# A change to a kernel

A Trainium2 kernel in raw Bass. Each change is traced through the code before it is run; then its result is given, and at the end why.

## The inputs

From the reference program:

~~~python
D_MODEL = 1024
BATCH = 1
SEQ = 512
DEPTH = 1
DEC_BATCH = 8
DEC_SEQ = 4
PAST_LEN = 4096
PAGE_SIZE = 128
W_POOL = D_MODEL // 2
POOL_WINDOWS = (2, 4, 8, 16)
N_POOL_GROUPS = len(POOL_WINDOWS)
POOL_GC = W_POOL // N_POOL_GROUPS
POOL_HIST = max(POOL_WINDOWS) - 1
W_SGU = D_MODEL // 2
SGU_HEADS = 4
SGU_HC = W_SGU // SGU_HEADS
CHUNK = 128
W_CONV = D_MODEL // 2
CONV_WIDTH = 31
CONV_HIST = CONV_WIDTH - 1
N_BRANCH = 3
IN_COLS = W_POOL + 2 * W_SGU + 2 * W_CONV + N_BRANCH * D_MODEL
N_GROUPS = 4
EXPERTS_PER_GROUP = 8
N_EXPERTS = N_GROUPS * EXPERTS_PER_GROUP
TOP_K_INNER = 2
D_EXPERT = D_MODEL // 2
MOE_BLOCK = 128
EPS = 1e-6
kernel_name = 'hybrid_pool_sgu_conv_hmoe_step'
_drawn_inputs = setup_inputs
def setup_inputs(seed: int = 0) -> dict:
    key = jax.random.key(seed)
    ks = jax.random.split(key, 32)
    f32 = jnp.float32
    def nrm(k, shape, scale):
        return jax.random.normal(k, shape, f32) * scale
    L = DEPTH
    return {
        'x_prompt': nrm(ks[0], (BATCH, SEQ, D_MODEL), 1.0),
        'x_sample': nrm(ks[1], (DEC_BATCH, DEC_SEQ, D_MODEL), 1.0),
        'state_pool': nrm(ks[2], (L, DEC_BATCH, POOL_HIST, W_POOL), 1.0),
        'state_conv': nrm(ks[3], (L, DEC_BATCH, CONV_HIST, W_CONV), 0.5),
        'mix_norm_g': 1.0 + nrm(ks[4], (L, D_MODEL), 0.05),
        'w_in': nrm(ks[5], (L, D_MODEL, IN_COLS), D_MODEL ** -0.5),
        'pool_w': nrm(ks[6], (L, N_POOL_GROUPS, POOL_GC, POOL_GC), POOL_GC ** -0.5),
        'pool_scale': 1.0 + nrm(ks[7], (L, W_POOL), 0.1),
        'sgu_norm_g': 1.0 + nrm(ks[8], (L, W_SGU), 0.05),
        'sgu_norm_b': nrm(ks[9], (L, W_SGU), 0.02),
        'sgu_w': nrm(ks[10], (L, SGU_HEADS, CHUNK, CHUNK), CHUNK ** -0.5),
        'sgu_b': 1.0 + nrm(ks[11], (L, SGU_HEADS, CHUNK), 0.1),
        'conv_w': nrm(ks[12], (L, CONV_WIDTH, W_CONV), CONV_WIDTH ** -0.5),
        'conv_b': nrm(ks[13], (L, W_CONV), 0.02),
        'conv_norm_g': 1.0 + nrm(ks[14], (L, W_CONV), 0.05),
        'conv_norm_b': nrm(ks[15], (L, W_CONV), 0.02),
        'w_branch_pool': nrm(ks[16], (L, W_POOL, D_MODEL), W_POOL ** -0.5),
        'w_branch_sgu': nrm(ks[17], (L, W_SGU, D_MODEL), W_SGU ** -0.5),
        'w_branch_conv': nrm(ks[18], (L, W_CONV, D_MODEL), W_CONV ** -0.5),
        'w_out': nrm(ks[19], (L, D_MODEL, D_MODEL), D_MODEL ** -0.5),
        'ffn_norm_g': 1.0 + nrm(ks[20], (L, D_MODEL), 0.05),
        'w_group': nrm(ks[21], (L, D_MODEL, N_GROUPS), D_MODEL ** -0.5),
        'b_group': nrm(ks[22], (L, N_GROUPS), 0.01),
        'w_router': nrm(ks[23], (L, D_MODEL, N_EXPERTS), D_MODEL ** -0.5),
        'b_router': nrm(ks[24], (L, N_EXPERTS), 0.01),
        'w_gate_e': nrm(ks[25], (L, N_EXPERTS, D_MODEL, D_EXPERT), D_MODEL ** -0.5),
        'w_up_e': nrm(ks[26], (L, N_EXPERTS, D_MODEL, D_EXPERT), D_MODEL ** -0.5),
        'w_down_e': nrm(ks[27], (L, N_EXPERTS, D_EXPERT, D_MODEL), D_EXPERT ** -0.5),
        'final_norm_g': 1.0 + nrm(ks[28], (D_MODEL,), 0.05),
    }
def setup_inputs(seed=0):
    import zlib
    import numpy as np
    out = dict(_drawn_inputs(seed))
    spreads = {}
    factors = {'b_router': 4.28}
    for name, (base, spread) in spreads.items():
        noise = np.random.default_rng([zlib.crc32(name.encode()), seed]).standard_normal(out[name].shape)
        drawn = base * np.exp(spread * noise) if base else spread * noise
        out[name] = __import__('jax').numpy.asarray(drawn.astype(out[name].dtype))
    for name, factor in factors.items():
        out[name] = (out[name] * factor).astype(out[name].dtype)
    return out
~~~

## The kernel

This version passes the check below. Parts that the changes do not touch are left out, as marked.

~~~python
from contextlib import ExitStack
import concourse.bass as bass
import concourse.mybir as mybir
import numpy as np
from concourse.alu_op_type import AluOpType as ALU
F32 = mybir.dt.float32
F32R = mybir.dt.float32r
I32 = mybir.dt.int32
ACT = mybir.ActivationFunctionType
AX = mybir.AxisListType.X
P = 128
D = 1024
KD = D // P
W = 512
KW = W // P
SEQ = 512
NSEQ, STEP = 8, 4
NS = NSEQ * STEP
T = SEQ + NS
HT = T // 2
NCH = SEQ // P + 1
PH, CH = 15, 30
TAPS = 31
WINDOWS = (2, 4, 8, 16)
NG, EPG, NE = 4, 8, 32
DE = 512
CAP = 64
MAXB = T // CAP
NOVF = (2 * T - 1) // CAP
NBLK = NE + NOVF
EPS = 1e-6
OFF = 8192.0
PEXT = PH + SEQ + NSEQ * (PH + STEP)
CEXT = CH + SEQ + NSEQ * (CH + STEP)
IN_COLS = W * 5 + 3 * D
def chunk_rows(c):
    return P if c < NCH - 1 else NS
def _columns(parts):
    at, out = 0, {}
    for name, n in parts:
        out[name] = slice(at, at + n)
        at += n
    return out, at
CONST, NCONST = _columns([
    ("ident", P), ("causal", P), ("before", P), ("ones", P), ("blocks", NS),
    ("expert", NE), ("group_of", NE), ("group", NG), ("place", P), ("block", NBLK), ("token2", NCH),
    ("valid", NCH), ("half", 1), ("steps", MAXB), ("further", NOVF), ("count", NG * 16), ("pad", 1),
])
def shape_constants():
# ... lines 50 to 60 left out
    c[:, CONST["place"]] = p % CAP
    c[:, CONST["block"]] = np.arange(NBLK)
    token = np.arange(NCH)[None, :] * P + p[:, None]
    c[:, CONST["token2"]] = 2 * token
# ... lines 65 to 71 left out
def build(nc, d, out):
    ctx = ExitStack()
    with ctx:
        program(nc, d, out, ctx)
def program(nc, d, out, ctx):
    def sb(name, shape, dt=F32):
        return ctx.enter_context(nc.sbuf_tensor(name, shape, dt))
    def next_place():
        return (nc.sbuf_base + 31) // 32 * 32
    def over(name, shape, dt, tensor_at, first=0):
        return nc.alloc_sbuf_tensor_at(name, shape, dt, offset=tensor_at + 4 * first)
    def sem(name):
        return ctx.enter_context(nc.semaphore(name))
    ctx.enter_context(nc.allow_non_contiguous_dma(reason="block-diagonal corner of the SGU weights"))
    gu0_at = next_place()
    gu0 = sb("gu0", [P, 2, KD, DE])
    ring = sb("ring", [P, 4 * D])
    slot1_at = next_place()
    slot1 = sb("slot1", [P, 12 * D])
    xx_at = next_place()
    xx = sb("xx", [P, 2 * KD * T])
    xh = sb("xh", [P, NCH * D])
    ybr_at = next_place()
    ybr = sb("ybr", [P, 3, KW, T])
    mid_at = next_place()
    mid = sb("mid", [P, 4736])
    cst = sb("cst", [P, NCONST])
    bias_rows = sb("bias_rows", [P, KW, P])
    pool_w = sb("pool_w", [P, KW, P])
    param = sb("param", [P, 160])
    row_a = sb("row_a", [P, T])
    router = sb("router", [P, KD, NG + NE])
    router_b = sb("router_b", [P, NG + NE])
    stat = sb("stat", [P, 112])
    gate_of = sb("gate_of", [P, 2, NCH])
    gidx = sb("gidx", [P, NBLK], I32)
    sidx = sb("sidx", [P, NBLK], I32)
    idx_now = sb("idx_now", [P, 4], I32)
    ovf = sb("ovf", [P, NOVF + 1], I32)
    ps = ctx.enter_context(nc.psum_tensor("ps", [P, 8, 512], F32))
    w_high = [over(f"w_high{s}", [P, KD, 256], F32R, gu0_at, s * 2 * D) for s in range(2)]
    w_low = [over(f"w_low{s}", [P, KD, 256], F32R, gu0_at, (2 + s) * 2 * D) for s in range(2)]
    x_high = over("x_high", [P, KD, T], F32R, xx_at)
    x_low = over("x_low", [P, KD, T], F32R, xx_at, KD * T)
    y_high = [over(f"y_high{b}", [P, KW, T], F32R, slot1_at, q * KW * T) for b, q in enumerate((2, 0, 1))]
    y_low = [over(f"y_low{b}", [P, KW, T], F32R, ybr_at, b * KW * T) for b in range(3)]
    m_high = over("m_high", [P, KD, T], F32R, slot1_at, 12 * D - KD * T)
    m_low = over("m_low", [P, KD, T], F32R, mid_at)
    wring = [ring[:, s * 2 * D:(s + 1) * 2 * D].rearrange("p (k n) -> p k n", k=KD) for s in range(2)]
    gu = [gu0[:], slot1[:, 0:8 * D].rearrange("p (m k f) -> p m k f", m=2, k=KD)]
    dn = [x.rearrange("p (k n) -> p k n", n=D) for x in (ring[:], slot1[:, 8 * D:12 * D])]
    proj = slot1[:, 0:16 * T].rearrange("p (q t) -> p q t", t=T)
    cext = slot1[:, 16 * T:16 * T + KW * CEXT].rearrange("p (q t) -> p q t", t=CEXT)
    step_w = slot1[0:NS, 16 * T + KW * CEXT:][:, 0:KW * NS].rearrange("p (h s) -> p h s", s=NS)
    states = slot1[:, KW * T:KW * T + 4 * W].rearrange("p (q t) -> p q t", t=W)
    x = xh[:].rearrange("p (c n) -> p c n", n=D)
    squares = proj[:, 3 * KW:4 * KW]
    gates = xh[:, 0:4 * T].rearrange("p (q t) -> p q t", t=T)
    tmp = [xh[:, 4 * T + i * PEXT:][:, 0:PEXT] for i in range(2)]
    pool_hist = xh[:, 4 * T + 2 * PEXT:][:, 0:KW * NSEQ * PH].rearrange("p (q t) -> p q t", t=NSEQ * PH)
    xT = xx[:, 0:KD * T].rearrange("p (k t) -> p k t", t=T)
    late_rows = xx[:, KD * T:]
    ffn_row, final_row = (late_rows[:, i * D:(i + 1) * D] for i in range(2))
    pool_d = mid[:, 0:KW * T].rearrange("p (q t) -> p q t", t=T)
    vn = mid[:, KW * T:KW * T + NCH * W].rearrange("p (c n) -> p c n", n=W)
    merged = mid[:, 0:KD * T].rearrange("p (q t) -> p q t", t=T)
    conv_rows = mid[:, 0:2 * W].rearrange("p (a n) -> p a n", n=W)
    pool_rows = mid[:, 2 * W:3 * W]
    sgu_w_rows = mid[:, 3 * W:4 * W].rearrange("p (h s) -> p h s", s=P)
    param_rows = mid[:, 4 * W:4 * W + 2 * P].rearrange("p (a n) -> p a n", n=P)
    junk = mid[:, 4 * W + 2 * P:4 * W + 2 * P + D]
    ya, yb, yc = (ybr[:, n] for n in range(3))
    sgu_rows = ybr[:, 1].rearrange("p q t -> p (q t)")[:, 0:2 * W].rearrange("p (a n) -> p a n", n=W)
    wsT = ybr[:, 1, KW - 1, 0:KW * P].rearrange("p (h t) -> p h t", t=P)
    flat_y = ybr[:].rearrange("p a q t -> p (a q t)")
    xn2 = flat_y[:, 0:NCH * D].rearrange("p (c n) -> p c n", n=D)
    at = [0]
    def scratch(*shape):
        n = int(np.prod(shape))
        v = mid[:, at[0]:at[0] + n]
        at[0] += n
        assert at[0] <= 4736
        if len(shape) == 2:
            v = v.rearrange("p (a b) -> p a b", b=shape[1])
        return v
    flat_x = xx[:, 0:KD * T]
    xg = [flat_x[:, s * 512:(s + 1) * 512] for s in range(2)]
    yo = [flat_x[:, 1024 + s * 512:][:, 0:512] for s in range(2)]
    hid = [flat_x[:, 2048 + s * 256:][:, 0:256] for s in range(2)]
    hT = [flat_x[:, 2560 + s * 256:][:, 0:256].rearrange("p (c m) -> p c m", c=2) for s in range(2)]
    sig = [flat_x[:, 3072 + s * 256:][:, 0:256] for s in range(2)]
    xgT = [flat_y[:, 5120 + s * 512:][:, 0:512].rearrange("p (c m) -> p c m", c=4) for s in range(2)]
    const = {k: cst[:, v] for k, v in CONST.items()}
    ident = const["ident"]
    MG, PSC, CB, CG, CNB, TAP = 0, 8, 12, 16, 20, 24
    xn2_dram = nc.dram_tensor("xn2_rows", (T, D), F32, kind="Internal").ap()
    y_dram = nc.dram_tensor("expert_rows", (T * 2 * 2, W), F32, kind="Internal").ap()
    def slot(r):
        return ps[:, 2 * r:2 * r + 2, 0:HT]
    def slot_flat(r, n=T):
        return ps[:, 2 * r:2 * r + 2, :].rearrange("p b n -> p (b n)")[:, 0:n]
    def halves(v):
        return v.rearrange("p (b n) -> p b n", b=2)
    def y_place(c):
        if c < 4:
            return gu0[:].rearrange("p m k f -> p (m k f)")[:, c * 2 * D:(c + 1) * 2 * D]
        return slot1[:, 0:2 * D]
    def halves_at(t, q):
        return t[:, bass.ds(q, 1)].rearrange("p a (b n) -> p (a b) n", b=2)
    logits = scratch(NCH, NG + NE)
    group_exp = scratch(NCH, NG)
    cand = scratch(NCH, NE)
    masked = scratch(NCH, NE)
    one_hot = [scratch(NCH, NE) for _ in range(2)]
    chosen_mask = scratch(NCH, NE)
    rank = scratch(NCH, NE)
    before_chunk = scratch(NCH + 1, NE)
    small = scratch(40, NCH)
    pair_exp = small[:, 0]
    at_place = [scratch(NCH, P) for _ in range(2)]
    in_block = [late_rows[:, 2 * D + i * NCH * 2 * NBLK:][:, 0:NCH * 2 * NBLK].rearrange("p (c n) -> p c n", c=NCH)
                for i in range(2)]
    junk_h = bias_rows[:].rearrange("p h t -> p (h t)")
    further = scratch(4, NE)
    compare = scratch(NE, MAXB)
    compare_e = scratch(NOVF, NE)
    at_further = scratch(1, NOVF)[:, 0]
    cand_b = scratch(NCH, NBLK)
    by_step = scratch(NCH, MAXB)
    x_loaded = sem("x_loaded")
# ... lines 202 to 204 left out
    late_loaded = sem("late_loaded")
    norm_rows_loaded = sem("norm_rows_loaded")
    high_ready = sem("high_ready")
    low_ready = sem("low_ready")
# ... lines 209 to 212 left out
    product = sem("product")
# ... lines 214 to 243 left out
    xn2_done = sem("xn2_done")
    xn2_stored = sem("xn2_stored")
    logits_in = sem("logits_in")
    exp_in = sem("exp_in")
    exp_done = sem("exp_done")
    chosen = sem("chosen")
    tables_in = sem("tables_in")
    routed = sem("routed")
    states_stored = sem("states_stored")
    outs_stored = sem("outs_stored")
    gu_loaded = [sem(f"gu_loaded{s}") for s in range(2)]
    dn_loaded = [sem(f"dn_loaded{s}") for s in range(2)]
    xg_loaded = [sem(f"xg_loaded{s}") for s in range(2)]
    waits_met = sem("waits_met")
    scattered = [sem(f"scattered{s}") for s in range(2)]
    xg_turned = sem("xg_turned")
    xgT_ready = sem("xgT_ready")
    gu_done = sem("gu_done")
    sig_ready = sem("sig_ready")
    hid_ready = sem("hid_ready")
    hid_turned = sem("hid_turned")
    hT_ready = sem("hT_ready")
    dn_done = sem("dn_done")
    yo_ready = sem("yo_ready")
    gather_idx = [sem(f"gather_idx{s}") for s in range(2)]
# ... lines 269 to 276 left out
    N_SETUP = 12
    A_SETUP, D_SETUP = KD + 2, KD + 2
    N_PROJ, A_PROJ = N_SETUP + 16, A_SETUP + 16
    N_V, A_V = N_PROJ + NCH, A_PROJ + NCH
    N_G0, A_G0 = N_V + 4, A_V + 4
    N_S, A_S, D_S = N_G0 + 11, A_G0 + 2 + KW, D_SETUP + 5 + KW
    NJ = D // (2 * P)
    N_D1, A_D1, D_D1 = N_S + 8 * (NJ - 1), A_S + 4 * (NJ - 1), D_S + 4 * (NJ - 1)
    N_D2, D_D2 = N_D1 + 6, D_D1 + 6
    N_B, A_B, D_B = N_D2 + 16, A_D1 + 8, D_D2 + 8
    N_O, D_O = N_B + 2 * NCH, D_B + 2 * NCH
    N_T, A_T, D_T = N_O + KD, A_B + KD // 2, D_O + KD // 2
    N_L, D_L = N_T + 1, D_T + 1
    w_in = d["w_in"][0]
    proj_cols = [3 * W, 3 * W + 256, 4 * W, 4 * W + 256, 0, 256, W, W + 256, 2 * W, 2 * W + 256]
    def gate_pair(b, j):
        return w_in[:, 5 * W + b * D + j * 256:][:, 0:256]
    def branch_pair(b, j):
        return d[("w_branch_pool", "w_branch_sgu", "w_branch_conv")[b]][0][:, j * 256:(j + 1) * 256]
# ... lines 296 to 304 left out
    FIRST_OUT = len(pairs) - 4
    LATE_TAPS = 3
    EARLY_TAPS = TAPS - LATE_TAPS * (NJ - 1)
    def expert_gu(m, e):
        w = d["w_gate_e" if m == 0 else "w_up_e"][0]
        return w[bass.ds(e, 1)].rearrange("e (h p c) f -> p (e h) (c f)", h=2, c=4)
    def expert_dn(e):
        return d["w_down_e"][0][bass.ds(e, 1)].rearrange("e (h p c) n -> p (e h) (c n)", h=2, c=2)
    @block.sync
    def _(sp):
# ... lines 315 to 318 left out
        for first, name in ((MG, "mix_norm_g"), (PSC, "pool_scale"), (CB, "conv_b"), (CG, "conv_norm_g"), (CNB, "conv_norm_b")):
            rows = d[name][0].rearrange("(k c) -> k c", c=P)
            sp.dma_start(param_rows[first:first + rows.shape[0], 1], rows).then_inc(param_loaded, 16)
        for n in range(2):
            sp.dma_start(wring[n], pairs[n].rearrange("(k p) n -> p k n", p=P)).then_inc(wring_loaded[n], 16)
# ... lines 324 to 332 left out
        late = [
            (pool_w[:], d["pool_w"][0].rearrange("g c n -> c g n")),
            (sgu_rows[:, 0], d["sgu_norm_g"][0].partition_broadcast(P)),
            (sgu_rows[:, 1], d["sgu_norm_b"][0].partition_broadcast(P)),
            (bias_rows[:], d["sgu_b"][0].partition_broadcast(P)),
            (router[:, :, 0:NG], d["w_group"][0].rearrange("(k p) n -> p k n", p=P)),
            (router[:, :, NG:], d["w_router"][0].rearrange("(k p) n -> p k n", p=P)),
            (router_b[:, 0:NG], d["b_group"][0].partition_broadcast(P)),
            (router_b[:, NG:], d["b_router"][0].partition_broadcast(P)),
        ]
        for dst, src in late:
# ... lines 344 to 346 left out
        for n in range(2, len(pairs)):
# ... lines 348 to 353 left out
                for b in range(NSEQ):
                    r = slice(b * STEP, (b + 1) * STEP)
                    sp.dma_start(out["pool_sample"][0][b, PH - STEP:PH], states[r, 1]).then_inc(states_stored, 16)
                    sp.dma_start(out["conv_sample"][0][b, CH - STEP:CH], states[r, 3]).then_inc(states_stored, 16)
            if n == FIRST_OUT + 2:
                sp.wait_ge(merged_done, KD)
                sp.dma_start(x[:, 0:4], d["x_prompt"][0].rearrange("(c p) n -> p c n", p=P)).then_inc(x_again, 16)
                sp.dma_start(x[0:NS, 4], d["x_sample"].rearrange("b i n -> (b i) n")).then_inc(x_again, 16)
                sp.dma_start(ffn_row, d["ffn_norm_g"][0].partition_broadcast(P)).then_inc(norm_rows_loaded, 16)
                sp.dma_start(final_row, d["final_norm_g"].partition_broadcast(P)).then_inc(norm_rows_loaded, 16)
            sp.wait_ge(low_ready, n - 1)
            rows = pairs[n].rearrange("(k p) n -> p k n", p=P)
            sp.dma_start(wring[n % 2][:, 0:rows.shape[1]], rows).then_inc(wring_loaded[n % 2], 16)
        def load_gate_up(e, s, m):
            sp.dma_start(gu[s][:, m].rearrange("p (h c) f -> p h (c f)", h=2), expert_gu(m, e)).then_inc(gu_loaded[s], 16)
        load_gate_up(1, 1, 0)
        sp.wait_ge(low_ready, len(pairs))
        sp.dma_start(dn[0].rearrange("p (h c) n -> p h (c n)", h=2), expert_dn(0)).then_inc(dn_loaded[0], 16)
        sp.wait_ge(product, N_O)
        load_gate_up(0, 0, 0)
        load_gate_up(0, 0, 1)
        for c in range(NCH):
            sp.wait_ge(xn2_done, c + 1)
            n = chunk_rows(c)
            sp.dma_start(xn2_dram[c * P:c * P + n], xn2[0:n, c]).then_inc(xn2_stored, 16)
        load_gate_up(1, 1, 1)
        sp.dma_start(dn[1].rearrange("p (h c) n -> p h (c n)", h=2), expert_dn(1)).then_inc(dn_loaded[1], 16)
        def load_expert(e, s, after):
            sp.wait_ge(gu_done, after)
            for m in range(2):
                sp.dma_start(gu[s][:, m].rearrange("p (h c) f -> p h (c f)", h=2), expert_gu(m, e)).then_inc(gu_loaded[s], 16)
            sp.wait_ge(dn_done, after)
            sp.dma_start(dn[s].rearrange("p (h c) n -> p h (c n)", h=2), expert_dn(e)).then_inc(dn_loaded[s], 16)
        with sp.Fori(1, NE // 2) as i:
            for s in range(2):
                load_expert(2 * i + s, s, 2 * i + s - 1)
        sp.wait_ge(routed, 1)
        n_over = sp.value_load(ovf[0:1, NOVF:NOVF + 1], min_val=0, max_val=NOVF)
        with sp.Fori(0, NOVF) as j:
            with sp.If(n_over > j):
                e = sp.value_load(ovf[0:1, bass.ds(j, 1)], min_val=0, max_val=NE - 1)
                load_expert(e, 0, NE + j)
        sp.wait_ge(gu_done, n_over + NE)
        sp.wait_ge(dn_done, n_over + NE)
        sp.wait_ge(scattered[0], n_over * 16 + 16 * (NE // 2))
        sp.wait_ge(scattered[1], 16 * (NE // 2))
# ... lines 400 to 403 left out
        for c in range(NCH):
            sp.wait_ge(final_done, c + 1)
            n = chunk_rows(c)
            dst = out["y_prompt"][0][c * P:(c + 1) * P] if c < NCH - 1 else out["y_sample"].rearrange("b i n -> (b i) n")
            sp.dma_start(dst, x[0:n, c]).then_inc(outs_stored, 16)
        sp.wait_ge(outs_stored, 16 * (1 + NCH))
        sp.wait_ge(states_stored, 16 * (4 + 2 * NSEQ))
    @block.tensor
    def _(pe):
# ... lines 413 to 443 left out
        def column_tiles(s, rhs, kt, r, c):
            high, low = rhs
            for k in range(kt):
                for w, parts in ((w_high[s], (high, low)), (w_low[s], (high,))):
                    for half in range(2):
                        for part in parts:
                            last = pe.matmul(ps[:, 2 * r + half, 0:HT], w[:, k, c * P:(c + 1) * P],
                                             part[:, k, half * HT:(half + 1) * HT],
                                             start=(k == 0 and len(parts) == 2 and part is high),
                                             stop=(k == kt - 1 and len(parts) == 1))
            return last
        xs = (x_high, x_low)
        pe.wait_ge(act_took, A_SETUP)
        pe.wait_ge(dve_took, D_SETUP)
        with pe.Fori(0, 4) as i:
            for s in range(2):
                pe.wait_ge(low_ready, i * 2 + (s + 1))
# ... lines 461 to 465 left out
        def token_chunks(lhs, w, s):
            for c in range(NCH):
                n = chunk_rows(c)
                for k in range(KD):
                    last = pe.matmul(ps[0:n, c, s * 256:(s + 1) * 256], lhs[:, k, c * P:c * P + n], w[:, k],
                                     start=(k == 0), stop=(k == KD - 1))
                if s == 1:
                    last.then_inc(product, 1)
            if s == 0:
                last.then_inc(half_rows, 1)
# ... lines 476 to 498 left out
        for n, (rows, prompt, sample) in enumerate([
            (PH, lambda q: proj[:, 8 + q, SEQ - PH:SEQ], lambda q: proj[:, 8 + q, SEQ:T]),
            (CH, lambda q: cext[:, q, SEQ:SEQ + CH], lambda q: proj[:, q, SEQ:T]),
        ]):
# ... lines 503 to 547 left out
        def channel_sum(r, src):
            for half in range(2):
                for q in range(KW):
                    last = pe.matmul(ps[:, 2 * r + half, 0:HT], const["ones"], src[:, q, half * HT:(half + 1) * HT],
                                     start=(q == 0), stop=(q == KW - 1))
            last.then_inc(product, 1)
# ... lines 554 to 567 left out
        channel_sum(1, squares)
        with pe.Fori(0, NJ // 2) as i:
            for g in range(4):
                if g % 2 == 0:
# ... lines 572 to 580 left out
        pe.wait_ge(merged_low, KD)
        with pe.Fori(0, 2) as i:
            for s in range(2):
                pe.wait_ge(low_ready, i * 2 + (FIRST_OUT + s + 1))
# ... lines 585 to 589 left out
        for k in range(KD):
            if k >= 4:
                pe.wait_ge(*((act_took, A_B + (k - 4) // 2 + 1) if k % 2 == 0 else (dve_took, D_O + (k - 4) // 2 + 1)))
            for c in range(NCH):
                n = chunk_rows(c)
# ... lines 595 to 609 left out
        pe.wait_ge(tables_in, 2)
        for n, (pl, bl) in enumerate((at_place[k], in_block[k]) for k in range(2)):
            for c in range(NCH):
                last = pe.matmul(ps[:, 4, 0:2 * NBLK], pl[:, c], bl[:, c], start=(n == 0 and c == 0),
                                 stop=(n == 1 and c == NCH - 1))
        last.then_inc(product, 1)
        def turn_rows(e, s, turn, free):
            pe.wait_ge(xg_loaded[s], turn * 16 + 16)
            if free is not None:
                pe.wait_ge(xgT_ready, free)
            v = xg[s].rearrange("p (m c) -> p m c", c=4)
            for c in range(4):
                last = pe.transpose(ps[:, s, c * P:(c + 1) * P], v[:, :, c], ident)
            last.then_inc(xg_turned, 1)
        def gate_up(e, s, turn, free):
            pe.wait_ge(xgT_ready, e + 1)
            pe.wait_ge(gu_loaded[s], turn * 32 + 32)
            if free is not None:
                pe.wait_ge(hid_ready, free)
            for k in range(KD):
                for g in range(2):
                    last = pe.matmul(ps[g * CAP:(g + 1) * CAP, 2 + s].rearrange("p (m f) -> p m f", m=2),
                                     xgT[s][:, k % 4, (k // 4) * CAP:(k // 4 + 1) * CAP],
                                     gu[s][:, :, k, g * 256:(g + 1) * 256], start=(k == 0), stop=(k == KD - 1))
            last.then_inc(gu_done, 1)
        def turn_hidden(e, s, turn, free):
            pe.wait_ge(hid_ready, e + 1)
            if free is not None:
                pe.wait_ge(hT_ready, free)
            v = hid[s].rearrange("p (m c) -> p m c", c=2)
            for c in range(2):
                last = pe.transpose(ps[:, 4 + s, c * P:(c + 1) * P], v[:, :, c], ident)
            last.then_inc(hid_turned, 1)
        def down(e, s, turn, free):
            pe.wait_ge(hT_ready, e + 1)
            pe.wait_ge(dn_loaded[s], turn * 16 + 16)
            if free is not None:
                pe.wait_ge(yo_ready, free)
            for k in range(4):
                for g in range(2):
                    last = pe.matmul(ps[g * CAP:(g + 1) * CAP, 6 + s], hT[s][:, k % 2, (k // 2) * CAP:(k // 2 + 1) * CAP],
                                     dn[s][:, k, g * W:(g + 1) * W], start=(k == 0), stop=(k == 3))
            last.then_inc(dn_done, 1)
        pe.wait_ge(routed, 1)
        turn_rows(0, 0, 0, None)
        for e in range(2):
            gate_up(e, e, 0, None)
            turn_rows(e + 1, 1 - e, e, None if e == 0 else 1)
            turn_hidden(e, e, 0, None)
            down(e, e, 0, None)
        with pe.Fori(1, NE // 2 - 1) as i:
            for s in range(2):
                e, free = 2 * i + s, 2 * i + s - 1
                gate_up(e, s, i, free)
                turn_rows(e + 1, 1 - s, i + s, free + 1)
                turn_hidden(e, s, i, free)
                down(e, s, i, free)
        i = NE // 2 - 1
        for s in range(2):
            e, free = 2 * i + s, 2 * i + s - 1
            gate_up(e, s, i, free)
            if s == 0:
                turn_rows(e + 1, 1, i, free + 1)
            turn_hidden(e, s, i, free)
            down(e, s, i, free)
        n_over = pe.value_load(ovf[0:1, NOVF:NOVF + 1], min_val=0, max_val=NOVF)
        with pe.Fori(0, NOVF) as j:
            with pe.If(n_over > j):
                for stage in (turn_rows, gate_up, turn_hidden, down):
                    stage(NE + j, 0, NE // 2 + j, NE + j)
    @block.scalar
    def _(act):
        n_own = [0]
        def own(instruction):
            n_own[0] += 1
            instruction.then_inc(act_step, 1)
            act.wait_ge(act_step, n_own[0])
        def high_part(s, turn, kt=KD):
            act.wait_ge(wring_loaded[s], turn * 16 + 16)
            nc.scalar.copy(w_high[s][:, 0:kt], wring[s][:, 0:kt]).then_inc(high_ready, 1)
        act.wait_ge(x_loaded, 32)
# ... lines 691 to 712 left out
        def take_projections(lo, hi):
            with act.Fori(lo, hi) as i:
                for r in range(4):
                    act.wait_ge(product, i * 4 + (N_SETUP + r + 1))
                    nc.scalar.copy(halves_at(proj, i * 4 + r), slot(r)).then_inc(act_took, 1)
                    if r % 2 == 1:
                        high_part(r // 2, i + 1)
# ... lines 720 to 731 left out
        def take_gate(g, r):
            return nc.scalar.activation(halves(gates[:, g]), slot(r), ACT.Sigmoid).then_inc(act_took, 1)
        for g in range(4):
# ... lines 735 to 738 left out
            if g == 0:
                act.wait_ge(root_in, 2)
                nc.scalar.activation(stat[:, 20:20 + NCH], stat[:, 15:15 + NCH], ACT.Sqrt).then_inc(root, 1)
        for n, rows in enumerate((PH, CH)):
            act.wait_ge(product, N_G0 + n + 1)
            bank = (6, 0)[n]
            nc.scalar.copy(states[0:rows, 2 * n], ps[0:rows, bank])
            nc.scalar.copy(states[0:NS, 2 * n + 1], ps[0:NS, bank + 1]).then_inc(act_took, 1)
        for g in range(KW):
# ... lines 748 to 763 left out
        for q in range(KW):
            act.wait_ge(*((centred, q + 1) if q < KW - 1 else (dve_took, D_D1 + 1)))
            nc.scalar.activation(squares[:, q], yc[:, q], ACT.Square).then_inc(squared, 1)
        for b in range(2):
# ... lines 768 to 813 left out
        nc.scalar.activation(pair_exp, pair_exp, ACT.Exp).then_inc(exp_done, 1)
        def silu(e, s, turn, free):
            act.wait_ge(gu_done, e + 1)
            if free is not None:
                act.wait_ge(hid_ready, free)
            nc.scalar.activation(sig[s], ps[:, 2 + s, 0:256], ACT.Silu).then_inc(sig_ready, 1)
        def take_hidden(e, s, turn, free):
            act.wait_ge(hid_turned, e + 1)
            if free is not None:
                act.wait_ge(dn_done, free)
            nc.scalar.copy(hT[s].rearrange("p c m -> p (c m)"), ps[:, 4 + s, 0:256]).then_inc(hT_ready, 1)
        def take_output(e, s, turn, free):
            act.wait_ge(dn_done, e + 1)
            if free is not None:
                act.wait_ge(scattered[s], turn * 16)
            nc.scalar.copy(yo[s], ps[:, 6 + s]).then_inc(yo_ready, 1)
        for e in range(2):
            for stage in (silu, take_hidden, take_output):
                stage(e, e, 0, None)
        with act.Fori(1, NE // 2) as i:
            for s in range(2):
                for stage in (silu, take_hidden, take_output):
                    stage(2 * i + s, s, i, 2 * i + s - 1)
        act.wait_ge(routed, 1)
        n_over = act.value_load(ovf[0:1, NOVF:NOVF + 1], min_val=0, max_val=NOVF)
        with act.Fori(0, NOVF) as j:
# ... lines 840 to 849 left out
    def _(dve):
        v = nc.vector
        n_own = [0]
        def own(instruction):
            n_own[0] += 1
            instruction.then_inc(dve_step, 1)
            dve.wait_ge(dve_step, n_own[0])
        def wide(a, shape):
            return a.broadcast_to(shape)
# ... lines 859 to 936 left out
        def merge(i, first_slot, taken):
            dve.wait_ge(act_took, i * 4 + A_S)
            for b in range(4):
                m = halves_at(merged, i * 2 + b % 2)
                t = halves(tmp[b % 2][:, 0:T])
                dve.wait_ge(product, i * 8 + (N_S + b + 1) if first_slot == 0 else N_D1 + 1 + b + 1)
                v.tensor_tensor(m if b < 2 else t, slot((first_slot + b) % 4), halves(gates[:, b]), ALU.mult).then_inc(dve_took, 1)
                if b >= 2:
                    dve.wait_ge(dve_took, i * 4 + (taken + b + 1))
                    v.tensor_tensor(m, m, t, ALU.add).then_inc(merged_part, 1)
            dve.wait_ge(merged_part, i * 2 + 2)
        dve.wait_ge(outs_stored, 16)
        with dve.Fori(0, NJ - 1) as i:
            merge(i, 0, D_S)
            for k in range(LATE_TAPS):
# ... lines 952 to 955 left out
        for q in range(KW):
            v.scalar_tensor_tensor(halves(yc[:, q]), slot(0), -1.0 / W, halves(yc[:, q]), ALU.mult, ALU.add).then_inc(
                centred if q < KW - 1 else dve_took, 1)
        merge(NJ - 1, 1, D_S + 1)
        dve.wait_ge(product, N_D2)
# ... lines 961 to 971 left out
        for q in range(KW):
            dve.wait_ge(conv_high, q + 1)
            v.tensor_tensor(y_low[2][:, q], yc[:, q], y_high[2][:, q].bitcast(F32), ALU.subtract).then_inc(conv_low, 1)
        with dve.Fori(0, NJ // 2) as i:
            for b in range(4):
                m = halves_at(merged, i * 4 + b)
# ... lines 978 to 991 left out
                dve.wait_ge(product, N_B + i * NCH + c + 1)
                v.tensor_tensor(x[0:n, c, i * W:(i + 1) * W], ps[0:n, c], x[0:n, c, i * W:(i + 1) * W],
                                ALU.add).then_inc(dve_took, 1)
        dve.wait_ge(mean_sq, 2)
        own(v.tensor_tensor(stat[:, 50:55], stat[:, 40:45], stat[:, 45:50], ALU.add))
        v.tensor_scalar(stat[:, 50:55], stat[:, 50:55], 1.0 / D, EPS, ALU.mult, ALU.add).then_inc(root_in, 1)
        dve.wait_ge(root, 4)
        own(v.reciprocal(stat[:, 60:65], stat[:, 55:60]))
        dve.wait_ge(dve_took, D_O)
        dve.wait_ge(norm_rows_loaded, 32)
        for c in range(NCH):
            n = chunk_rows(c)
            v.scalar_tensor_tensor(xn2[0:n, c], x[0:n, c], stat[0:n, 60 + c:61 + c], ffn_row[0:n],
                                   ALU.mult, ALU.mult).then_inc(xn2_done, 1)
        own(v.memset(logits, 0.0))
        for k in range(1, KD, 2):
            dve.wait_ge(product, N_O + k + 1)
            v.tensor_copy(xT[:, k], slot_flat(k % 4)).then_inc(dve_took, 1)
        dve.wait_ge(product, N_T + 1)
        lg = ps[:, 0, 0:NCH * (NG + NE)].rearrange("p (c e) -> p c e", c=NCH)
        own(v.tensor_tensor(logits[:, 0:4], lg[:, 0:4], wide(router_b[:].unsqueeze(1), [P, 4, NG + NE]), ALU.add))
        own(v.tensor_tensor(logits[0:NS, 4], lg[0:NS, 4], router_b[0:NS], ALU.add))
        def s5(i):
            return small[:, i]
        def w5(i, n):
            return wide(small[:, i].unsqueeze(2), [P, NCH, n])
        def c5(name, n):
            return wide(const[name].unsqueeze(1), [P, NCH, n])
# ... lines 1020 to 1061 left out
        for k in range(2):
# ... lines 1063 to 1080 left out
            own(v.tensor_tensor(in_block[k][:, :, 0:NBLK], cand_b, wide(const["token2"].unsqueeze(2), [P, NCH, NBLK]), ALU.mult))
            v.tensor_tensor(in_block[k][:, :, NBLK:], cand_b, w5(14, NBLK), ALU.mult).then_inc(tables_in, 1)
            dve.wait_ge(tables_in, k + 1)
        dve.wait_ge(product, N_L + 2)
        own(v.tensor_scalar(gidx[:], ps[:, 4, 0:NBLK], const["half"], None, ALU.add))
        v.tensor_scalar(sidx[:], ps[:, 4, NBLK:2 * NBLK], const["half"], OFF, ALU.add, ALU.add).then_inc(routed, 1)
        def take_rows(e, s, turn, free):
            dve.wait_ge(xg_turned, e + 1)
            if free is not None:
                dve.wait_ge(gu_done, free)
            v.tensor_copy(xgT[s].rearrange("p c m -> p (c m)"), ps[:, s]).then_inc(xgT_ready, 1)
        def times_up(e, s, turn, free):
            dve.wait_ge(sig_ready, e + 1)
            if free is not None:
                dve.wait_ge(hid_turned, free)
            v.tensor_tensor(hid[s], sig[s], ps[:, 2 + s, 256:512], ALU.mult).then_inc(hid_ready, 1)
        dve.wait_ge(xn2_stored, 16 * NCH)
        take_rows(0, 0, 0, None)
        for e in range(2):
# ... lines 1100 to 1121 left out
        for c in range(NCH):
            n = chunk_rows(c)
            dve.wait_ge(final_root, c + 1)
            own(v.reciprocal(stat[0:n, 70 + c:71 + c], stat[0:n, 65 + c:66 + c]))
            v.scalar_tensor_tensor(x[0:n, c], x[0:n, c], stat[0:n, 70 + c:71 + c], final_row[0:n], ALU.mult, ALU.mult).then_inc(final_done, 1)
    @block.gpsimd
    def _(pool):
        g = nc.gpsimd
        n_own = [0]
        def own(instruction):
            n_own[0] += 1
            instruction.then_inc(pool_step, 1)
            pool.wait_ge(pool_step, n_own[0])
# ... lines 1135 to 1137 left out
        def low_part(s, n, kt=KD):
            pool.wait_ge(high_ready, n + 1)
            g.tensor_tensor(w_low[s][:, 0:kt], wring[s][:, 0:kt], w_high[s][:, 0:kt].bitcast(F32), ALU.subtract).then_inc(low_ready, 1)
        def window_sums(q):
            pool.wait_ge(act_took, A_SETUP + 8 + q + 1)
            p_q = proj[:, 2 * KW + q]
            own(g.memset(tmp[0][:, 0:PH], 0.0))
            own(g.tensor_copy(tmp[0][:, PH:PH + SEQ], p_q[:, 0:SEQ]))
            ext = tmp[0][:, PH + SEQ:].rearrange("p (b i) -> p b i", i=PH + STEP)
            own(g.tensor_copy(ext[:, :, 0:PH], pool_hist[:, q].rearrange("p (b i) -> p b i", i=PH)))
            own(g.tensor_copy(ext[:, :, PH:], p_q[:, SEQ:T].rearrange("p (b i) -> p b i", i=STEP)))
            for level in range(q + 1):
                src, dst, shift = tmp[level % 2], tmp[(level + 1) % 2], 1 << level
                own(g.tensor_tensor(dst[:, shift:], src[:, shift:], src[:, 0:PEXT - shift], ALU.add))
                own(g.tensor_copy(dst[:, 0:shift], src[:, 0:shift]))
        def less_token(q):
            s = tmp[(q + 1) % 2]
            w = float(WINDOWS[q])
            own(g.tensor_scalar(pool_d[:, q, 0:SEQ], s[:, PH:PH + SEQ], 1 / w, None, ALU.mult))
            own(g.tensor_tensor(pool_d[:, q, 0:16], s[:, PH:PH + 16], const["count"][:, 16 * q:16 * q + 16], ALU.mult))
            own(g.tensor_scalar(pool_d[:, q, SEQ:T].rearrange("p (b i) -> p b i", i=STEP),
                                s[:, PH + SEQ:].rearrange("p (b i) -> p b i", i=PH + STEP)[:, :, PH:], 1 / w, None, ALU.mult))
            g.tensor_tensor(pool_d[:, q], pool_d[:, q], proj[:, 2 * KW + q], ALU.subtract).then_inc(pool_done, 1)
# ... lines 1161 to 1185 left out
        for s in range(2):
            low_part(s, FIRST_OUT + 2 + s)
        def gather(e, s, turn, free):
            if free is not None:
                pool.wait_ge(xg_turned, free)
                pool.sem_inc(waits_met, 1)
            g.tensor_copy(idx_now[:, s:s + 1], gidx[:, bass.ds(e, 1)]).then_inc(gather_idx[s], 1)
            pool.wait_ge(gather_idx[s], turn + 1)
            pool.sem_inc(waits_met, 1)
            pool.indirect_dma_start(xg[s], None, xn2_dram.rearrange("t (h n) -> (t h) n", h=2),
                                    bass.IndirectOffsetOnAxis(ap=idx_now[:, s:s + 1], axis=0)).then_inc(xg_loaded[s], 16)
        def scatter(e, s, turn, free):
            if free is not None:
                pool.wait_ge(scattered[s], turn * 16)
                pool.sem_inc(waits_met, 1)
            g.tensor_copy(idx_now[:, 2 + s:3 + s], sidx[:, bass.ds(e, 1)]).then_inc(scatter_idx[s], 1)
            pool.wait_ge(scatter_idx[s], turn + 1)
            pool.wait_ge(yo_ready, e + 1)
            pool.sem_inc(waits_met, 1)
            pool.indirect_dma_start(y_dram, bass.IndirectOffsetOnAxis(ap=idx_now[:, 2 + s:3 + s], axis=0), yo[s], None,
                                    bounds_check=4 * T - 1, oob_is_err=False).then_inc(scattered[s], 16)
        pool.wait_ge(routed, 1)
        pool.wait_ge(xn2_stored, 16 * NCH)
        gather(0, 0, 0, None)
        gather(1, 1, 0, None)
# ... lines 1211 to 1226 left out
INPUTS = [
# ... lines 1228 to 1232 left out
OUTPUTS = [
# ... lines 1234 to 1237 left out
def kernel(**inputs):
    import concourse.bacc as bacc
    from concourse.bass_utils import run_bass_kernel_spmd
    nc = bacc.Bacc("TRN2", target_bir_lowering=False, num_devices=1)
    arrays = {name: np.ascontiguousarray(inputs[name]) for name in INPUTS}
    arrays["shape_constants"] = shape_constants()
    d = {name: nc.dram_tensor("in_" + name, a.shape, F32, kind="ExternalInput").ap() for name, a in arrays.items()}
    out = {name: nc.dram_tensor("out_" + name, shape, F32, kind="ExternalOutput").ap() for name, shape in OUTPUTS}
    build(nc, d, out)
    result = run_bass_kernel_spmd(nc, [{"in_" + name: a for name, a in arrays.items()}], core_ids=[0]).results[0]
    return tuple(result["out_" + name] for name, _ in OUTPUTS)
~~~

## The check

Each version is built for the chip and then run in the instruction-level simulator with its race detector on. The run must end, and the outputs must be finite and agree with the reference within bounds. A version can fail by a data race, a semaphore race, a deadlock, NaN or inf, wrong values, a read of memory that it has not written, or a refusal by the build. The simulator fills memory that was never written with NaN and refuses most reads of bytes that still belong to an earlier tile.

## Change 1, to the kernel above

~~~diff
--- before.py
+++ after.py
@@ -92,9 +92,7 @@
     xx = sb("xx", [P, 2 * KD * T])
     xh = sb("xh", [P, NCH * D])
     ybr_at = next_place()
-    ybr = sb("ybr", [P, 3, KW, T])
-    mid_at = next_place()
-    mid = sb("mid", [P, 4736])
+    work = sb("work", [P, 3 * KW * T + 4736])
     cst = sb("cst", [P, NCONST])
     bias_rows = sb("bias_rows", [P, KW, P])
     pool_w = sb("pool_w", [P, KW, P])
@@ -109,6 +107,9 @@
     idx_now = sb("idx_now", [P, 4], I32)
     ovf = sb("ovf", [P, NOVF + 1], I32)
     ps = ctx.enter_context(nc.psum_tensor("ps", [P, 8, 512], F32))
+    ybr = work[:, 0:3 * KW * T].rearrange("p (a q t) -> p a q t", a=3, t=T)
+    mid = work[:, 3 * KW * T:]
+    mid_at = ybr_at + 4 * 3 * KW * T
     w_high = [over(f"w_high{s}", [P, KD, 256], F32R, gu0_at, s * 2 * D) for s in range(2)]
     w_low = [over(f"w_low{s}", [P, KD, 256], F32R, gu0_at, (2 + s) * 2 * D) for s in range(2)]
     x_high = over("x_high", [P, KD, T], F32R, xx_at)
@@ -118,8 +119,12 @@
     m_high = over("m_high", [P, KD, T], F32R, slot1_at, 12 * D - KD * T)
     m_low = over("m_low", [P, KD, T], F32R, mid_at)
     wring = [ring[:, s * 2 * D:(s + 1) * 2 * D].rearrange("p (k n) -> p k n", k=KD) for s in range(2)]
-    gu = [gu0[:], slot1[:, 0:8 * D].rearrange("p (m k f) -> p m k f", m=2, k=KD)]
-    dn = [x.rearrange("p (k n) -> p k n", n=D) for x in (ring[:], slot1[:, 8 * D:12 * D])]
+    late_rows = xx[:, KD * T:]
+    gu = [m.rearrange("p (m k f) -> p m k f", m=2, k=KD) for m in (gu0[:].rearrange("p m k f -> p (m k f)"), slot1[:, 0:8 * D])]
+    SPARE = (3 * KW * T + 4736) // 2
+    gu.append(work[:, 0:2 * SPARE].rearrange("p (m n) -> p m n", m=2)[:, :, 0:4 * D].rearrange("p m (k f) -> p m k f", k=KD))
+    dn = [m.rearrange("p (k n) -> p k n", n=D) for m in (ring[:], slot1[:, 8 * D:12 * D], late_rows[:, 0:4 * D])]
+    flat_y = work[:, 0:3 * KW * T]
     proj = slot1[:, 0:16 * T].rearrange("p (q t) -> p q t", t=T)
     cext = slot1[:, 16 * T:16 * T + KW * CEXT].rearrange("p (q t) -> p q t", t=CEXT)
     step_w = slot1[0:NS, 16 * T + KW * CEXT:][:, 0:KW * NS].rearrange("p (h s) -> p h s", s=NS)
@@ -130,8 +135,7 @@
     tmp = [xh[:, 4 * T + i * PEXT:][:, 0:PEXT] for i in range(2)]
     pool_hist = xh[:, 4 * T + 2 * PEXT:][:, 0:KW * NSEQ * PH].rearrange("p (q t) -> p q t", t=NSEQ * PH)
     xT = xx[:, 0:KD * T].rearrange("p (k t) -> p k t", t=T)
-    late_rows = xx[:, KD * T:]
-    ffn_row, final_row = (late_rows[:, i * D:(i + 1) * D] for i in range(2))
+    ffn_row = final_row = late_rows[:, 0:D]
     pool_d = mid[:, 0:KW * T].rearrange("p (q t) -> p q t", t=T)
     vn = mid[:, KW * T:KW * T + NCH * W].rearrange("p (c n) -> p c n", n=W)
     merged = mid[:, 0:KD * T].rearrange("p (q t) -> p q t", t=T)
@@ -143,7 +147,6 @@
     ya, yb, yc = (ybr[:, n] for n in range(3))
     sgu_rows = ybr[:, 1].rearrange("p q t -> p (q t)")[:, 0:2 * W].rearrange("p (a n) -> p a n", n=W)
     wsT = ybr[:, 1, KW - 1, 0:KW * P].rearrange("p (h t) -> p h t", t=P)
-    flat_y = ybr[:].rearrange("p a q t -> p (a q t)")
     xn2 = flat_y[:, 0:NCH * D].rearrange("p (c n) -> p c n", n=D)
     at = [0]
     def scratch(*shape):
@@ -160,7 +163,7 @@
     hid = [flat_x[:, 2048 + s * 256:][:, 0:256] for s in range(2)]
     hT = [flat_x[:, 2560 + s * 256:][:, 0:256].rearrange("p (c m) -> p c m", c=2) for s in range(2)]
     sig = [flat_x[:, 3072 + s * 256:][:, 0:256] for s in range(2)]
-    xgT = [flat_y[:, 5120 + s * 512:][:, 0:512].rearrange("p (c m) -> p c m", c=4) for s in range(2)]
+    xgT = [work[:, SPARE + 4 * D + s * 512:][:, 0:512].rearrange("p (c m) -> p c m", c=4) for s in range(2)]
     const = {k: cst[:, v] for k, v in CONST.items()}
     ident = const["ident"]
     MG, PSC, CB, CG, CNB, TAP = 0, 8, 12, 16, 20, 24
@@ -189,7 +192,7 @@
     small = scratch(40, NCH)
     pair_exp = small[:, 0]
     at_place = [scratch(NCH, P) for _ in range(2)]
-    in_block = [late_rows[:, 2 * D + i * NCH * 2 * NBLK:][:, 0:NCH * 2 * NBLK].rearrange("p (c n) -> p c n", c=NCH)
+    in_block = [xx[:, i * NCH * 2 * NBLK:][:, 0:NCH * 2 * NBLK].rearrange("p (c n) -> p c n", c=NCH)
                 for i in range(2)]
     junk_h = bias_rows[:].rearrange("p h t -> p (h t)")
     further = scratch(4, NE)
@@ -251,8 +254,8 @@
     routed = sem("routed")
     states_stored = sem("states_stored")
     outs_stored = sem("outs_stored")
-    gu_loaded = [sem(f"gu_loaded{s}") for s in range(2)]
-    dn_loaded = [sem(f"dn_loaded{s}") for s in range(2)]
+    gu_loaded = [sem(f"gu_loaded{s}") for s in range(3)]
+    dn_loaded = [sem(f"dn_loaded{s}") for s in range(3)]
     xg_loaded = [sem(f"xg_loaded{s}") for s in range(2)]
     waits_met = sem("waits_met")
     scattered = [sem(f"scattered{s}") for s in range(2)]
@@ -360,15 +363,17 @@
                 sp.dma_start(x[:, 0:4], d["x_prompt"][0].rearrange("(c p) n -> p c n", p=P)).then_inc(x_again, 16)
                 sp.dma_start(x[0:NS, 4], d["x_sample"].rearrange("b i n -> (b i) n")).then_inc(x_again, 16)
                 sp.dma_start(ffn_row, d["ffn_norm_g"][0].partition_broadcast(P)).then_inc(norm_rows_loaded, 16)
-                sp.dma_start(final_row, d["final_norm_g"].partition_broadcast(P)).then_inc(norm_rows_loaded, 16)
             sp.wait_ge(low_ready, n - 1)
             rows = pairs[n].rearrange("(k p) n -> p k n", p=P)
             sp.dma_start(wring[n % 2][:, 0:rows.shape[1]], rows).then_inc(wring_loaded[n % 2], 16)
         def load_gate_up(e, s, m):
-            sp.dma_start(gu[s][:, m].rearrange("p (h c) f -> p h (c f)", h=2), expert_gu(m, e)).then_inc(gu_loaded[s], 16)
+            rows = gu[s][:, m].rearrange("p (h c) f -> p h (c f)", h=2)
+            sp.dma_start(rows, expert_gu(m, e)).then_inc(gu_loaded[s], 16)
+        def load_down(e, s):
+            sp.dma_start(dn[s].rearrange("p (h c) n -> p h (c n)", h=2), expert_dn(e)).then_inc(dn_loaded[s], 16)
         load_gate_up(1, 1, 0)
         sp.wait_ge(low_ready, len(pairs))
-        sp.dma_start(dn[0].rearrange("p (h c) n -> p h (c n)", h=2), expert_dn(0)).then_inc(dn_loaded[0], 16)
+        load_down(0, 0)
         sp.wait_ge(product, N_O)
         load_gate_up(0, 0, 0)
         load_gate_up(0, 0, 1)
@@ -377,17 +382,27 @@
             n = chunk_rows(c)
             sp.dma_start(xn2_dram[c * P:c * P + n], xn2[0:n, c]).then_inc(xn2_stored, 16)
         load_gate_up(1, 1, 1)
-        sp.dma_start(dn[1].rearrange("p (h c) n -> p h (c n)", h=2), expert_dn(1)).then_inc(dn_loaded[1], 16)
+        load_down(1, 1)
+        load_down(2, 2)
+        sp.wait_ge(xn2_stored, 16 * NCH)
+        sp.wait_ge(product, N_T)
+        load_gate_up(2, 2, 0)
+        sp.wait_ge(routed, 1)
+        load_gate_up(2, 2, 1)
         def load_expert(e, s, after):
             sp.wait_ge(gu_done, after)
             for m in range(2):
-                sp.dma_start(gu[s][:, m].rearrange("p (h c) f -> p h (c f)", h=2), expert_gu(m, e)).then_inc(gu_loaded[s], 16)
+                load_gate_up(e, s, m)
             sp.wait_ge(dn_done, after)
-            sp.dma_start(dn[s].rearrange("p (h c) n -> p h (c n)", h=2), expert_dn(e)).then_inc(dn_loaded[s], 16)
-        with sp.Fori(1, NE // 2) as i:
+            load_down(e, s)
+        for s in range(2):
+            load_expert(3 + s, s, 1 + s)
+        sp.wait_ge(dn_done, 3)
+        sp.dma_start(final_row, d["final_norm_g"].partition_broadcast(P)).then_inc(norm_rows_loaded, 16)
+        with sp.Fori(0, NE // 2 - 3) as i:
             for s in range(2):
-                load_expert(2 * i + s, s, 2 * i + s - 1)
-        sp.wait_ge(routed, 1)
+                load_expert(2 * i + 5 + s, s, 2 * i + 4 + s)
+        load_expert(NE - 1, 0, NE - 2)
         n_over = sp.value_load(ovf[0:1, NOVF:NOVF + 1], min_val=0, max_val=NOVF)
         with sp.Fori(0, NOVF) as j:
             with sp.If(n_over > j):
@@ -621,16 +636,16 @@
             for c in range(4):
                 last = pe.transpose(ps[:, s, c * P:(c + 1) * P], v[:, :, c], ident)
             last.then_inc(xg_turned, 1)
-        def gate_up(e, s, turn, free):
+        def gate_up(e, s, w, loads, free):
             pe.wait_ge(xgT_ready, e + 1)
-            pe.wait_ge(gu_loaded[s], turn * 32 + 32)
+            pe.wait_ge(gu_loaded[w], loads * 32)
             if free is not None:
                 pe.wait_ge(hid_ready, free)
             for k in range(KD):
                 for g in range(2):
                     last = pe.matmul(ps[g * CAP:(g + 1) * CAP, 2 + s].rearrange("p (m f) -> p m f", m=2),
                                      xgT[s][:, k % 4, (k // 4) * CAP:(k // 4 + 1) * CAP],
-                                     gu[s][:, :, k, g * 256:(g + 1) * 256], start=(k == 0), stop=(k == KD - 1))
+                                     gu[w][:, :, k, g * 256:(g + 1) * 256], start=(k == 0), stop=(k == KD - 1))
             last.then_inc(gu_done, 1)
         def turn_hidden(e, s, turn, free):
             pe.wait_ge(hid_ready, e + 1)
@@ -640,43 +655,41 @@
             for c in range(2):
                 last = pe.transpose(ps[:, 4 + s, c * P:(c + 1) * P], v[:, :, c], ident)
             last.then_inc(hid_turned, 1)
-        def down(e, s, turn, free):
+        def down(e, s, w, loads, free):
             pe.wait_ge(hT_ready, e + 1)
-            pe.wait_ge(dn_loaded[s], turn * 16 + 16)
+            pe.wait_ge(dn_loaded[w], loads * 16)
             if free is not None:
                 pe.wait_ge(yo_ready, free)
             for k in range(4):
                 for g in range(2):
                     last = pe.matmul(ps[g * CAP:(g + 1) * CAP, 6 + s], hT[s][:, k % 2, (k // 2) * CAP:(k // 2 + 1) * CAP],
-                                     dn[s][:, k, g * W:(g + 1) * W], start=(k == 0), stop=(k == 3))
+                                     dn[w][:, k, g * W:(g + 1) * W], start=(k == 0), stop=(k == 3))
             last.then_inc(dn_done, 1)
         pe.wait_ge(routed, 1)
         turn_rows(0, 0, 0, None)
-        for e in range(2):
-            gate_up(e, e, 0, None)
-            turn_rows(e + 1, 1 - e, e, None if e == 0 else 1)
-            turn_hidden(e, e, 0, None)
-            down(e, e, 0, None)
-        with pe.Fori(1, NE // 2 - 1) as i:
-            for s in range(2):
-                e, free = 2 * i + s, 2 * i + s - 1
-                gate_up(e, s, i, free)
-                turn_rows(e + 1, 1 - s, i + s, free + 1)
-                turn_hidden(e, s, i, free)
-                down(e, s, i, free)
-        i = NE // 2 - 1
-        for s in range(2):
-            e, free = 2 * i + s, 2 * i + s - 1
-            gate_up(e, s, i, free)
-            if s == 0:
-                turn_rows(e + 1, 1, i, free + 1)
-            turn_hidden(e, s, i, free)
-            down(e, s, i, free)
+        for e in range(3):
+            gate_up(e, e % 2, e, 1, e - 1 if e > 1 else None)
+            turn_rows(e + 1, (e + 1) % 2, (e + 1) // 2, e if e else None)
+            turn_hidden(e, e % 2, e // 2, e - 1 if e > 1 else None)
+            down(e, e % 2, e, 1, e - 1 if e > 1 else None)
+        with pe.Fori(0, NE // 2 - 2) as i:
+            for w in range(2):
+                e = 2 * i + 3 + w
+                gate_up(e, 1 - w, w, i + 2, e - 1)
+                turn_rows(e + 1, w, i + 2, e)
+                turn_hidden(e, 1 - w, i + 1 + w, e - 1)
+                down(e, 1 - w, w, i + 2, e - 1)
+        e = NE - 1
+        gate_up(e, 1, 0, NE // 2, e - 1)
+        turn_hidden(e, 1, e // 2, e - 1)
+        down(e, 1, 0, NE // 2, e - 1)
         n_over = pe.value_load(ovf[0:1, NOVF:NOVF + 1], min_val=0, max_val=NOVF)
         with pe.Fori(0, NOVF) as j:
             with pe.If(n_over > j):
-                for stage in (turn_rows, gate_up, turn_hidden, down):
-                    stage(NE + j, 0, NE // 2 + j, NE + j)
+                turn_rows(NE + j, 0, NE // 2 + j, NE + j)
+                gate_up(NE + j, 0, 0, NE // 2 + 1 + j, NE + j)
+                turn_hidden(NE + j, 0, NE // 2 + j, NE + j)
+                down(NE + j, 0, 0, NE // 2 + 1 + j, NE + j)
     @block.scalar
     def _(act):
         n_own = [0]
@@ -998,7 +1011,7 @@
         dve.wait_ge(root, 4)
         own(v.reciprocal(stat[:, 60:65], stat[:, 55:60]))
         dve.wait_ge(dve_took, D_O)
-        dve.wait_ge(norm_rows_loaded, 32)
+        dve.wait_ge(norm_rows_loaded, 16)
         for c in range(NCH):
             n = chunk_rows(c)
             v.scalar_tensor_tensor(xn2[0:n, c], x[0:n, c], stat[0:n, 60 + c:61 + c], ffn_row[0:n],
~~~

### Trace

1. The hunks in order.
 - `ybr` and `mid` become views of one tensor `work` of 3·4·544 + 4736 = 11264 floats; `mid_at = ybr_at + 4 * 3 * KW * T`.
 - A third weight slot is added: `gu[2]` in `work`, `dn[2]` in `late_rows[:, 0:4 * D]`. `flat_y` is redefined.
 - `ffn_row = final_row = late_rows[:, 0:D]`.
 - `xgT` moves to `work[:, SPARE + 4 * D ...]`; `in_block` moves to the start of `xx`.
 - `gu_loaded` and `dn_loaded` have three semaphores each.
 - SP: the `final_row` load moves after `sp.wait_ge(dn_done, 3)`; expert 2 is preloaded; the load loop is renumbered.
 - PE: `gate_up` and `down` take a weight slot `w` and a count `loads`; the loops are renumbered.
 - DVE: `dve.wait_ge(norm_rows_loaded, 32)` becomes 16.

2. Geometry. `SPARE` = 5632. `ybr` is work[0:6528] and `mid` is work[6528:11264]. `gu[2]` m=0 is work[0:4096] and m=1 is work[5632:9728]. `xgT` is work[9728:10752], inside the tensor. `mid_at` is 26112 bytes past `ybr_at`, where the `mid` view starts and a multiple of 32. The split `p m (k f)` gives 8·512 = 4096. SBUF use is unchanged apart from padding. The matmul's moving operand has two runs of 256 floats 5632 apart in one partition row, an ordinary free-dimension stride.

3. Is work[0:4096] free when expert 2's gate weights land? It holds `xn2` chunks 0 to 3, read by the DRAM stores and by the PE transposes. SP runs `sp.wait_ge(xn2_stored, 16 * NCH)` and `sp.wait_ge(product, N_T)`, and N_T = N_O + 8 counts all eight turned column tiles. The older `y_low` readers precede the `xn2` writes. Closed.

4. Is work[5632:9728] free for the up weights? It covers mid[0:3200], the routing scratch. SP waits `routed` first. DVE raises that on the `sidx` write, after `dve.wait_ge(product, N_L + 2)`, which covers PE's reads of `at_place` and `in_block`. The ACT exponent precedes the tables. `xgT` covers mid[3200:4224] and DVE writes it after its own `routed` increment. The lines between 1020 and 1061 are left out, but their results feed `routed`; DVE's wait for the ACT exponent is likely among them, and then this closes.

5. `in_block` is 5·96 = 480 floats each, xx[0:960], which is `xT` for k=0 and part of k=1. The logits matmuls read `xT`; DVE passes `dve.wait_ge(product, N_T + 1)` before building the tables. `xg[0]` and `xg[1]` are gathered into xx[0:1024] only after Pool's `pool.wait_ge(routed, 1)`. Closed at both ends.

6. Does `load_down(2, 2)` overwrite `ffn_row` under its reader? The SP loop just before it waits `xn2_done` up to 5, and those five increments are on the instructions that read `ffn_row`. The `x_low` data under the rest of `late_rows` was consumed before `merged_done`. Closed.

7. Weight slots by hand. Loads: 0→0, 1→1, 2→2, 3→0 after 1, 4→1 after 2.
 - Loop i=0: 5→0 after 4, 6→1 after 5. `gu_done` ≥ 4 means experts 0 to 3 are done, and 3 was the last in slot 0.
 - i=6: 17→0 after 16, 18→1 after 17; the former tenants 15 and 16 are done.
 - i=12: 29→0 after 28, 30→1 after 29. Then 31→0 after 30; its former tenant is 29.
 - Slot 0 receives 0, 3, 5, …, 31: 16 loads, matching `NE // 2`. Slot 1 receives 15, matching i + 2 at i = 13. Overflow asks for 17 + j, the next load.

8. PE banks and row slots. With e = 2i + 3 + w, parity is 1 − w, as used. `turn_rows(e + 1, w, i + 2, e)` handles expert 2i + 4 + w, whose turn is i + 2. First trip: expert 4, slot 0, count 48, its third gather. Middle, i=6, w=1: e=16, s=0, turn 8, next rows 17. Last, i=13, w=1: e=30, next rows 31, slot 1, turn 15. The peeled expert 31 turns no rows. The `free` value e − 1 for `hid_ready` means expert e − 2, the bank's earlier user, has been consumed.

9. Deadlock? `sp.wait_ge(routed, 1)` sits before the second half of expert 2, and routing needs only `xn2`, the logits and norm row 1. `dn_done` ≥ 3 needs experts 0 to 2, all loaded by then. The removed `routed` wait before `sp.value_load` is covered by the earlier one. No cycle.

10. Can both increments of `norm_rows_loaded` meet the wait for 16? The second DMA is issued after `dn_done` ≥ 3. That follows routing, which follows DVE passing the wait for 16. So that wait is unambiguous.

11. Who waits for the new `final_row` load? The write is `sp.dma_start(final_row, d["final_norm_g"]...)` with `.then_inc(norm_rows_loaded, 16)`, taking the semaphore to 32. The read is DVE's last loop: `final_row[0:n], ALU.mult, ALU.mult`. The old order came from the wait for 32, now 16. The loop waits only `final_root` and its own reciprocal.

12. Does another chain order the write before the read? SP issues the load, then later expert loads and the final row loads, and consumers wait on those semaphores. Issue is ordered, completion is not: the Trainium skill's DMA page says completion is not FIFO per issuing engine and names the full completion semaphore as the ordering a kernel has. The strongly ordered semaphore write holds per SDMA engine only, and a different `k` for another transfer leaves engines uncovered. `dn_done`, `gu_done` and `scattered` carry nothing about this DMA.

13. DVE's lines 1100 to 1121 are left out and not altered; SP's 400 to 403 likewise. No printed line waits for 32. In the former program DVE had already seen 32 long before, so the old tail needed no second wait.

14. Weighing. Slots, counts, overlaps and deadlock checks close. What stays open is the read of `final_row` against a DMA whose completion nobody is shown to await. In time the row lands many experts earlier, so the values would probably be right; the missing edge holds on every schedule, which is a matter for the race detector. The forecast is a data race on `late_rows[:, 0:D]`, with the reservation that a hidden line might hold the wait or the detector might order transfers of one queue.

Verdict before the run: it fails with a data race (chance of passing: 17 in 100).

### Result

The version passed the check.

## Why change 1 passed

A near version failed with a data race:

~~~text
RaceCondition: Single-core race (core 0)
WRITE(work) without proper synchronization with prior op READ(work) which is PE instruction #3335, but this WRITE is only synchronized with PE instructions through #3334. The current op is SDMA packets on HWDGE queue of SP (qSPDynamicHW) engines 0,1,2,3,4,5,6,7,8,9,10,11,12,13,14,15 (#127 on engine 0).
Prior Instruction I-2212 :  PE Matmult wait:S[xn2_done]>=5 out=[dt.float32@ps_set:[[4096, 128], [1, 128]]] in=[dt.float32@cst_set:[[888, 128], [1, 128]], dt.float32@work_set:[[11264, 128], [1, 128]]] start_tensor_calc=True stop_tensor_calc=True is_transpose=True tile_size=(128, 128) tile_position=(0, 0) 
[cut]
~~~

From that version to this one:

~~~diff
--- before.py
+++ after.py
@@ -386,4 +386,5 @@
         load_down(2, 2)
         sp.wait_ge(xn2_stored, 16 * NCH)
+        sp.wait_ge(product, N_T)
         load_gate_up(2, 2, 0)
         sp.wait_ge(routed, 1)
~~~

The easiest break is `gu[2]`: its gate half is work[0:4096], where `xn2` chunks 0 to 3 lie. They have two kinds of reader: the stores to `xn2_dram` and the PE transposes. `sp.wait_ge(xn2_stored, 16 * NCH)` orders only the stores. `sp.wait_ge(product, N_T)`, with N_T = N_O + KD, makes SP wait for all eight turned column tiles before `load_gate_up(2, 2, 0)`.

The near version lacks only that line. Its message names an SP-queue WRITE to `work` against PE #3335, a transpose reading `work`, with the write ordered only through #3334. The write is likely `load_gate_up(2, 2, 0)`; the message does not name the source line.

The moved `final_row` load is also ordered. It and expert 5's gate/up loads each span 128 partitions, so each uses all 16 engines. The Trainium skill's DMA page says an engine's semaphore write lands only after its earlier writes. Expert 5 waits for `gu_loaded[0]` at 96, then `gu_done`, `silu`, `sig_ready` and DVE's `times_up` follow, ahead of DVE's last loop. That the detector uses this edge is likely; an unprinted wait could also serve.

On a chip. No chip run of this version is shown, and a pass in the simulator leaves that open.

The trace in hindsight. Step 12 went wrong: "a different `k` for another transfer leaves engines uncovered". It assumed such a difference without counting. `final_row` is 128 partitions with `partition_broadcast(P)` as source, and the gate/up rows are 128 partitions on both sides, so k = 16 for both. The skill's strong ordering, engine by engine, then covers the whole row. Its claim that `dn_done`, `gu_done` and `scattered` carry nothing about this DMA is therefore false: PE's wait for 96 on `gu_loaded[0]` precedes expert 5's `gu_done`, which its `dn_done` and its scatter follow, and `times_up` takes it to DVE through `sig_ready`.

Step 14's "the missing edge holds on every schedule" falls with it; step 11 lists the last loop's own waits correctly, but the edge comes from a wait before that loop. Step 3 did close the near version's fault, with the right line. The slot and count work in steps 7 and 8 recounts correctly.

To carry over. When a weight slot is laid over a buffer, list every reader of the old bytes and find what orders each before the load, since here the stores' semaphore says nothing about PE's reads. Before calling a DMA unawaited, count k for it and for later awaited DMAs on its queue.
